# A change to a kernel

A Trainium2 kernel in raw Bass. Each change is traced through the code before it is run; then its result is given, and at the end why.

## The inputs

From the reference program:

~~~python
D_MODEL = 1024
BATCH = 1
SEQ = 256
DEPTH = 1
MEM_LEN = 256
MLA_NOPE = 128
MLA_ROPE = 64
MLA_V = 128
MLA_HEADS = D_MODEL // MLA_V
MLA_KV_RANK = 256
GLA_HEADS = 4
GLA_DK = D_MODEL // 2 // GLA_HEADS
GLA_DV = D_MODEL // GLA_HEADS
GLA_GATE_RANK = 16
GLA_GATE_NORMALIZER = 16.0
GLA_CHUNK = 64
MEM_HEADS = 4
MEM_DQK = 64
MEM_DV = D_MODEL // MEM_HEADS
N_BRANCHES = 3
D_FF = 4 * D_MODEL
ATTN_BLOCK = 128
ROPE_THETA = 10000.0
EPS = 1e-6
IN_SPLITS = (
    MLA_HEADS * (MLA_NOPE + MLA_ROPE),
    MLA_KV_RANK,
    MLA_ROPE,
    GLA_HEADS * GLA_DK,
    GLA_HEADS * GLA_DK,
    GLA_HEADS * GLA_DV,
    GLA_GATE_RANK,
    GLA_HEADS * GLA_DV,
    MEM_HEADS * MEM_DQK,
    N_BRANCHES * D_MODEL,
)
D_IN = sum(IN_SPLITS)
GRID_W = 64
CTX_LEN = 256
HEAD_DIM = 64
A_HEADS = 8
A_KV_HEADS = 2
A_GROUPS = A_HEADS // A_KV_HEADS
B_HEADS = 8
B_KV_HEADS = 2
B_GROUPS = B_HEADS // B_KV_HEADS
WINDOW = 128
BLOCK = 128
D_FF_2 = 2816
CONV_WIDTH = 3
LN_EPS = 1e-5
N_MOD = 6
def setup_inputs(seed=0):
    out = dict(first_inputs(seed))
    for name, value in second_inputs(seed + 1).items():
        if name != "x":
            out[name + "_2"] = value
    return out
def setup_inputs(seed=0):
    import zlib
    import numpy as np
    out = dict(_drawn_inputs(seed))
    spreads = {}
    factors = {'g_mix': 4.041,
     'b_gate': 8.0,
     'g_ckv': 8.0,
     'g_q_nope': 8.0,
     'g_k_nope': 8.0,
     'g_q_rope': 8.0,
     'g_k_rope': 8.0,
     'b_gla_gate': 8.0,
     'g_gla_out': 8.0,
     'g_mem': 8.0,
     'g_q_mem': 8.0,
     'g_k_mem': 8.0,
     'g_ffn': 3.334,
     'ctx_2': 8.0,
     'c_ctx_2': 6.141,
     'b_mod_2': 5.738,
     'b_in_2': 8.0,
     'attn_sink_2': 8.0,
     'q_norm_g_2': 8.0,
     'k_norm_g_2': 8.0,
     'w_branch_b_2': 2.958,
     'ln1_b_2': 2.876,
     'conv_b_2': 8.0,
     'ln2_b_2': 2.85}
    for name, (base, spread) in spreads.items():
        noise = np.random.default_rng([zlib.crc32(name.encode()), seed]).standard_normal(out[name].shape)
        drawn = base * np.exp(spread * noise) if base else spread * noise
        out[name] = jnp.asarray(drawn.astype(out[name].dtype))
    for name, factor in factors.items():
        out[name] = (out[name] * factor).astype(out[name].dtype)
    return out
~~~

## The kernel

This version passes the check below. Parts that the changes do not touch are left out, as marked.

~~~python
from contextlib import ExitStack
import numpy as np
import concourse.bass as bass
import concourse.mybir as mybir
F32 = mybir.dt.float32
F32R = mybir.dt.float32r
I32 = mybir.dt.int32
I8 = mybir.dt.int8
ALU = mybir.AluOpType
ACT = mybir.ActivationFunctionType
AX = mybir.AxisListType
P = 128
D = 1024
SEQ = 256
T = SEQ // P
KT = D // P
NEG = -1e30
EPS = 1e-6
H_MLA, NOPE, ROPE, V_MLA, KV_RANK = 8, 128, 64, 128, 256
H_GLA, DK_GLA, DV_GLA, GATE_RANK = 4, 128, 256, 16
H_MEM, DQ_MEM, DV_MEM = 4, 64, 256
# ... lines 22 to 24 left out
COL = {}
for _name, _w in WIDTHS.items():
    COL[_name] = sum(WIDTHS[n] for n in list(WIDTHS)[:list(WIDTHS).index(_name)])
HEADS, KVH, HD = 8, 2, 64
GROUP = HEADS // KVH
# ... lines 30 to 34 left out
RING = 4
UNIT = 2
COLS = 512
AHEAD = 3
class Order:
    def __init__(self, eng, sem):
        self.eng, self.sem, self.n, self.i, self.per = eng, sem, 0, None, 0
    def done(self, ins):
        self.n += 1
        ins.then_inc(self.sem, 1)
        self.eng.wait_ge(self.sem, self.n if self.i is None else self.n + self.per * self.i)
    def enter(self, i, per):
        self.i, self.per, self.n0 = i, per, self.n
# ... lines 48 to 69 left out
        self.no, self.unit, self.landed, self.cols = {}, {}, [], []
# ... lines 71 to 77 left out
        self.units = len(self.landed)
    def bank(self, name):
        return self.no[name] % 2, self.no[name] // 2
PLAN = Plan()
# ... lines 82 to 89 stand in the diff
MOD_LOOP = 3
# ... lines 91 to 93 left out
MLA_PAIRS, AB_PAIRS = H_MLA // 2, HEADS * T
AB_FILL = ["IN3", "IN4", "IN5", "IN6", "BA0", "BA1"]
AB_LAST = 2
def mla_units(j):
    return (1, 3, 4, 6, 8)[min(j, MLA_PAIRS)]
def ab_units(j):
# ... lines 100 to 106 stand in the diff
    out = ["vec.0"] + g("me", 4) + ["vec.1", "vec.2", "vec.3"] + g("h", 4) + ["aT", "z.0", "z.1", "mqT", "mkT", "ck"]
    out += attention_t("MEM", H_MEM)
    out += g("gqT", 2) + g("gkT", 2) + mod(0, 4) + g("go", 4)
    out += ["qn.0", "qn.1", "qn.2", "qn.3", "qr.0", "qr.1", "kp"] + g("kn", 4)
# ... lines 111 to 120 stand in the diff
    out = []
# ... lines 122 to 128 left out
def pairs_t(name, n, extra={}):
    out = []
    for p in range(n):
        out += [f"{name}.PT{2 * p}", f"{name}.PT{2 * p + 1}", f"{name}.O{p}"] + extra.get(p, [])
    return out
T_USE = uses(t_names())
S_USE = uses([f"MEM.{i}" for i in range(H_MEM)] + ["gla.0.0", "gla.0.1", "gla.off"]
# ... lines 136 to 150 left out
def hybrid_kernel(nc, a, out):
    ctx = ExitStack()
    with ctx:
        def sem(name):
            return ctx.enter_context(nc.semaphore(name))
        def sb(name, shape, dt=F32, room=None):
            room = base if room is None else room
            v = nc.alloc_sbuf_tensor_at(name, shape, dt, offset=room.at)
            room.take(int(np.prod(shape[1:])) * (1 if dt is I8 else 4))
            return v
        base = Room(16512)
        acc = [ctx.enter_context(nc.psum_tensor(f"acc{i}", [P, T, COLS], F32)) for i in range(2)]
        tb = [ctx.enter_context(nc.psum_tensor(f"turned{i}", [P, COLS], F32)) for i in range(2)]
# ... lines 164 to 168 left out
        lta = [sb(f"lta_{n}", [P, KT, SEQ], F32R) for n in ("hi", "lo")]
        ident = sb("ident", [P, P])
# ... lines 171 to 177 left out
        x3c = sb("x3c", [P, 16])
# ... lines 179 to 182 left out
        bias = sb("bias", [P, 2, COLS])
        wm = sb("wm", [P, KT // UNIT, UNIT, COLS])
        modrow = sb("modrow", [STRIP_ROWS, COLS])
        turn = sb("turn", [P, 2, COLS])
        prob = sb("prob", [P, 2, COLS])
        probT = sb("probT", [P, 2, COLS])
        work = sb("work", [P, T, D])
        stat = sb("stat", [P, 8, 16])
        soft = sb("soft", [P, 4, 10])
# ... lines 192 to 218 left out
        o_mla = ar(4096, T, D)
# ... lines 220 to 242 left out
        room = ar(4096, T * H_MLA, NOPE)
# ... lines 244 to 248 left out
        ltb = [sb(f"ltb_{n}", [P, KT, SEQ], F32R, shared) for n in ("hi", "lo")]
        last = shared.here()
        kvx = sb("kvx", [P, T, COLS], F32, shared)
# ... lines 252 to 257 left out
        three = later.here()
        qkv = sb("qkv", [P, T, 1536], F32, three)
        qT = [sb(f"qT_{b}", [P, HEADS // 2, SEQ], F32, three) for b in "ab"]
# ... lines 261 to 267 stand in the diff
        actT = [sb(f"act_{n}", [P, FT2, SEQ], F32R, four) for n in ("hi", "lo")]
        upv = [prob, probT]
        conv = [sb("conv", [P, 4, SEQ], F32, four)[:], work[:, 0].rearrange("p (j s) -> p j s", j=4)]
        sig = sb("sig", [P, 2, SEQ], F32, last)
        tap = sb("tap", [P, 4, 4], F32, last)
        landed = [sem(f"weights_landed{i}") for i in range(RING)]
        hi_ready, split_ready, unit_used = sem("hi_ready"), sem("split_ready"), sem("unit_used")
        panel_out = [sem(f"panel_out{i}") for i in range(2)]
        t_full = [sem(f"turned_full{i}") for i in range(2)]
        t_free = [sem(f"turned_free{i}") for i in range(2)]
        s_full = [sem(f"scores_full{i}") for i in range(2)]
        s_free = [sem(f"scores_free{i}") for i in range(2)]
        lt_hi, lt_ready = sem("stationary_hi"), sem("stationary_ready")
        soft_ready = sem("maxima_ready")
        mod_landed = [sem(f"mod_landed{i}") for i in range(KT // UNIT)]
# ... lines 283 to 292 left out
        def ev(name):
            if name not in once:
                once[name] = sem(name)
            return once[name]
# ... lines 297 to 312 left out
        def keys(eng, done, br):
            k0, x0 = 768 * br + 512, 256 * br
            for t in range(T):
                turned_keys = heads(work[:, t, 512:640], KVH)
                rope_2d(eng, done, turned_keys, heads(qkv[:, t, k0:k0 + 128], KVH), KVH, t, work[:, t, 640:1024])
                for j, src in enumerate((turned_keys, heads(kvx[:, t, x0:x0 + 128], KVH))):
                    done(eng.tensor_copy(kdup[:, j, t, :].rearrange("p (h e c) -> p h e c", e=2, c=HD),
                                         src.unsqueeze(2).broadcast_to([P, KVH, 2, HD])))
            eng.sem_inc(ev(("kA_normed", "kB_normed")[br]), 1)
        def queries(eng, done, br, t):
# ... lines 323 to 329 stand in the diff
                    (heads(kvx[:, t, 256:384], KVH), stat[:, 3, 4 + 2 * t:6 + 2 * t], "k_norm_g_2",
                     heads(qT[1][:, 2 + t, 0:128], KVH)))
        BIASED = ["G20", "G21", "G10", "G11", "G00", "G01", "CX"] + [f"IN{c}" for c in range(7)]
        STEPS = {"MEM": (0, H_MEM), "MLA": (H_MEM, H_MLA), "AB": (H_MEM + H_MLA, 2 * HEADS * T)}
        n_gate = {n: i for i, n in enumerate(BIASED)}
        def lt_done(name, g=3):
            return 4 * LT_ORDER.index(name) + g + 1
        block = ctx.enter_context(nc.Block())
        def rows(w, k):
            return w[k * UNIT * P:(k + 1) * UNIT * P, :].rearrange("(k p) n -> p k n", p=P)
        def loads_of(name, k):
            w, w2 = a["w_in"], a["w_in_2"]
            kind, c = name.rstrip("0123456789"), int("".join(ch for ch in name if ch.isdigit()) or 0)
            if kind == "MK":
                first, n = [(0, 256), (256, COLS), (256 + COLS, COLS)][c]
# ... lines 345 to 453 left out
        def _(pool):
# ... lines 455 to 522 left out
            pool.sem_inc(ev("rope_turned"), 1)
# ... lines 524 to 527 left out
            for t in range(T):
                for v, _, _, square in normed(t):
                    order.done(pool.tensor_tensor(square, v, v, ALU.mult))
                pool.sem_inc(ev("ab_sq"), 1)
            pool.wait_ge(ev("ab_inverse"), 1)
            for t in range(T):
                for v, s, gain, _ in normed(t):
# ... lines 535 to 541 stand in the diff
                queries(pool, order.done, 1, t)
            pool.sem_inc(ev("qB_normed"), 1)
            pool.sem_inc(conv_free, 2)
            def conv_product(c, i=None):
# ... lines 546 to 552 left out
                pool.tensor_tensor(lo, cv[:, 2:4], hi.bitcast(F32), ALU.subtract).then_inc(conv_mul, 1)
                pool.wait_ge(conv_mul, c + 1 + 2 * d)
                pool.sem_inc(conv_free, 1)
# ... lines 556 to 560 left out
            conv_product(10)
# ... lines 562 to 568 stand in the diff
                last = k == units_of(name) - 1
                if k == 0 and 0 in tokens:
                    pe.wait_ge(panel_out[s], cnt + 1 + dc)
                if 0 in tokens:
                    pe.wait_ge(split_ready, RING + u + 1 + du)
                for t in tokens:
                    for kk in range(UNIT):
                        tok = slice(t * P, (t + 1) * P)
                        pairs = [(1, whi), (0, whi), (0, wlo)]
                        for j, (part, w) in enumerate(pairs):
                            ins = pe.matmul(acc[s][:, t, 0:n], lhs[part][:, kt0 + kk, tok], w[:, u % RING, kk, 0:n],
                                            start=(k == 0 and kk == 0 and j == 0),
# ... lines 581 to 593 stand in the diff
                        lt_wait(new, k)
                    unit(name, k, lhs, n)
            def t_begin(name):
                b, k = T_USE[name]
                pe.wait_ge(t_free[b], k + 1)
                return tb[b], t_full[b]
            def turn_tokens(name, src, kts=KT, ready=None, per=2, groups=None, after=0):
                for g in groups or range(kts // 2):
                    if ready and g % per == 0:
                        pe.wait_ge(ev(ready), after + g // per + 1)
# ... lines 604 to 614 left out
            def attend(name, n, scores, blocks, values, fill_a=None, fill_b=None, after=None):
# ... lines 616 to 619 left out
                for i in range(n + 1):
                    if i + 1 < n:
                        score(i + 1)
                    if i < n:
# ... lines 624 to 626 left out
                        pe.wait_ge(s_free[b], k + 2)
# ... lines 628 to 634 left out
                    if i >= 1:
                        b, k = T_USE[f"{name}.PT{i - 1}"]
                        pe.wait_ge(t_free[b], k + 2)
                        bank, full = t_begin(f"{name}.O{i - 1}")
# ... lines 639 to 651 stand in the diff
                        b, k = S_USE[f"{name}.{i}"]
                        pe.wait_ge(s_free[b], k + 2)
                        bank, full = t_begin(f"{name}.PT{i}")
                        for j in range(blocks):
                            ins = pe.transpose(bank[:, P * j:P * j + P], prob[:, e, P * j:P * j + P], ident[:])
                        ins.then_inc(full, 1)
                    if p + 1 < n:
                        score(p + 1)
                    fill_units(p + 1)
                    for e in range(2):
                        b, k = T_USE[f"{name}.PT{2 * p + e}"]
# ... lines 663 to 668 stand in the diff
                bank, full = t_begin(f"mod.{c}")
# ... lines 670 to 672 left out
                for k in range(KT // UNIT):
                    pe.wait_ge(mod_landed[k], 16 * (c + 1))
                    for kk in range(UNIT):
                        kt = UNIT * k + kk
# ... lines 677 to 679 left out
                    ins.then_inc(mod_free if kt < KT - 1 else full, 1)
# ... lines 681 to 688 left out
            def lt_wait(name, g=3):
                pe.wait_ge(lt_ready, lt_done(name, g))
# ... lines 691 to 911 left out
            for c in range(2):
                for k in range(D_FF // P // UNIT):
# ... lines 914 to 925 left out
                    if c == 0 and k % 2 == 0:
                        for g in range(2):
                            b, n = T_USE[f"WU{k // 2}.{g}"]
                            pe.wait_ge(t_free[b], n + 2)
                    unit(f"WD{c}", k, ff)
            for k in range(4):
                if k == 1:
                    p, n = PLAN.bank("WD1")
                    pe.wait_ge(panel_out[p], n + 2)
                    turn_tokens("x2", x, groups=(2, 3))
# ... lines 936 to 955 stand in the diff
                            c = P * (2 * g + j)
                            ins = pe.transpose(bank[:, 256 * j + P * t:256 * j + P * t + P],
                                               work[:, t, c:c + P], ident[:])
                    ins.then_inc(full, 1)
            def turned(*names):
                for g in names:
# ... lines 962 to 970 stand in the diff
                return p // (HEADS // 2 * T), p % (HEADS // 2 * T) // T, p % T
            def ab_scores(p, banks):
                br, hp, t = ab_pair(p)
                if p == AB_PAIRS // 2:
                    turned("kB.0", "kB.1", "qB.0", "qB.1")
                return [pe.matmul(banks[e][:, :], qT[br][64 * e:64 * e + 64, hp, P * t:P * t + P],
                                  kT[br][64 * e:64 * e + 64, 2 * hp // GROUP, :], start=True, stop=True)
# ... lines 978 to 1035 stand in the diff
            for k in range(4):
                if k == 2:
                    turn_tokens("ym", ym, ready="ym_ready", per=1, groups=(2, 3))
                lt_wait("ym", k)
# ... lines 1040 to 1047 left out
                    ins.then_inc(full, 1)
            for t in range(T):
# ... lines 1050 to 1056 stand in the diff
                    turn_x3(1)
                lt_wait("x3", k // 2)
                unit("UP0", k, ltb, tokens=(0,))
            for k in range(RING):
                lt_wait("x3", 2 + k // 2)
                unit("UP0", k, ltb, tokens=(1,))
            def conv_turn(c, i=None):
                s, k = PLAN.bank(f"UP{c}")
                pe.wait_ge(panel_out[s], k + 2 + (i if i is not None else 0))
                for g in range(2):
                    b, k = T_USE[f"UP{c}.{g}"]
                    pe.wait_ge(t_free[b], k + 1 + (2 * i if i is not None else 0))
# ... lines 1069 to 1087 left out
        def last_unit(name):
            return PLAN.unit[name] + units_of(name) - 1
        @block.scalar
        def _(act):
# ... lines 1092 to 1100 left out
            def ahead(pos):
                while cursor[0] < min(pos + AHEAD, PLAN.units):
                    split(cursor[0])
                    cursor[0] += 1
# ... lines 1105 to 1111 left out
            def lt_act(name, lt, groups=range(4), before=None):
                for g in groups:
                    if before:
                        before(g)
                    b, k = T_USE[f"{name}.{g}"]
                    act.wait_ge(t_free[b], k + 2)
                    act.copy(lt[0][:, 2 * g:2 * g + 2, :].rearrange("p a b -> p (a b)"), turn[:, g % 2])\
                        .then_inc(lt_hi, 1)
# ... lines 1120 to 1144 left out
            def attend_pairs(name, n, exps, first, units, blocks, between=None, after=None):
                def exp(p):
                    for e in range(2):
                        i = 2 * p + e
                        g = STEPS[name][0] + i
                        b, _ = S_USE[f"{name}.{i}"]
                        act.wait_ge(soft_ready, g + 1)
                        exps(i, e, g % 4, sc[b]).then_inc(s_free[b], 1)
                ahead(first)
                exp(0)
                for p in range(n):
                    ahead(first + units(p))
                    if p >= 1:
                        b, k = T_USE[f"{name}.O{p - 1}"]
                        act.wait_ge(t_full[b], k + 1)
                    for e in range(2):
                        t_out(f"{name}.PT{2 * p + e}", probT[:, e, 0:P * blocks], P * blocks)
                    if between:
                        between(p)
                    if p + 1 < n:
                        exp(p + 1)
                    else:
                        ahead(first + units(n))
                    if after:
                        after(p)
# ... lines 1170 to 1346 left out
            u0 = PLAN.unit["WU1"]
# ... lines 1348 to 1362 left out
            ahead(PLAN.unit["IN0"] - 1)
# ... lines 1364 to 1370 stand in the diff
                ahead(last_unit(name) + 1)
                act.wait_ge(panel_out[s], k + 2)
                act.activation(gate2[:, :, c:c + COLS], gate2[:, :, c:c + COLS], ACT.Sigmoid).then_inc(gate_sig, 1)
# ... lines 1374 to 1376 left out
            def keys_out(br):
                for g in range(KVH):
                    t_out(f"{('kA', 'kB')[br]}.{g}", kT[br][:, g, :])
# ... lines 1380 to 1387 stand in the diff
                    act.activation(soft[:, row, 6:7], GAIN["attn_sink_2"][:, h:h + 1], ACT.Exp,
                                   bias=soft[:, row, 2:3], scale=-1.0)
                return act.activation(prob[:, slot, :], bank[:], ACT.Exp, bias=soft[:, row, 2:3],
                                      scale=HD ** -0.5, accum_out=soft[:, row, 4:5])
            def ab_between(i):
                if i == 1:
                    sqrt("ab", stat[:, 2:4, :])
            def ab_after(i):
                if i == AB_KEYS:
# ... lines 1397 to 1410 stand in the diff
            def root(name, t):
                act.wait_ge(ev(f"{name}_var"), t + 1)
                v = stat[:, 1, 3 + 2 * t:4 + 2 * t]
                act.activation(v, v, ACT.Sqrt).then_inc(ev(f"{name}_std"), 1)
            def x3_turned(t, g):
# ... lines 1416 to 1429 stand in the diff
            u0 = PLAN.unit["UP0"] - AHEAD
            ahead(u0 + 1)
# ... lines 1432 to 1479 left out
        def _(dve):
# ... lines 1481 to 1494 left out
            def ahead(pos):
                while cursor[0] < min(pos + AHEAD, PLAN.units):
                    split(cursor[0])
                    cursor[0] += 1
# ... lines 1499 to 1589 left out
            def attend(name, n, maxima, sums, weigh, at_scores, at_turn, after=None):
                def softmax(i):
# ... lines 1592 to 1595 left out
                    maxima(i, soft[:, g % 4], sc[b]).then_inc(soft_ready, 1)
                softmax(0)
                for i in range(n + 1):
                    if i + 1 < n:
                        softmax(i + 1)
                    if i >= 1:
                        b, k = S_USE[f"{name}.{i - 1}"]
                        dve.wait_ge(s_free[b], k + 2)
                        sums(i - 1, soft[:, (STEPS[name][0] + i - 1) % 4])
                    ahead(at_turn(i))
                    if i >= 1:
                        b, k = T_USE[f"{name}.O{i - 1}"]
                        dve.wait_ge(t_full[b], k + 1)
# ... lines 1609 to 1615 stand in the diff
                    for e in range(2):
# ... lines 1617 to 1637 stand in the diff
                b, k = T_USE[f"vec.{g}"]
                dve.wait_ge(t_full[b], k + 1)
                if g < 2:
                    first, n = ((0, 8), (8, 88))[g]
# ... lines 1642 to 1647 left out
                dve.sem_inc(t_free[b], 1)
# ... lines 1649 to 1758 left out
            ins.then_inc(t_free[b], 1)
            dve.wait_ge(t_free[b], k + 2)
            dve.sem_inc(ev("ck_turned"), 1)
# ... lines 1762 to 1768 left out
            def mem_maxima(i, s, bank):
                done(dve.tensor_reduce(s[:, 0:2], bank[:].rearrange("p (t k) -> p t k", t=T), AX.X, ALU.max))
# ... lines 1771 to 1776 stand in the diff
                if 1 <= i < 3:
# ... lines 1778 to 1785 left out
                    if i == 1:
                        dve.wait_ge(ev("c_sig"), 1)
                        done(dve.tensor_tensor(sic[:], sic[:], vcol[:, ROWS["c_2"][0]:ROWS["c_2"][0] + 16], ALU.mult))
                        dve.sem_inc(ev("sic_ready"), 1)
# ... lines 1790 to 1910 left out
            def mla_after(p):
# ... lines 1912 to 1918 left out
            def mix(c):
                part = slice(COLS * c, COLS * c + COLS)
                b, k = T_USE[f"MLA.O{MLA_PAIRS // 2 * (c + 1) - 1}"]
                dve.wait_ge(t_free[b], k + 2)
# ... lines 1923 to 1932 stand in the diff
            for c in range(2):
                name, part = f"WO{c}", slice(COLS * c, COLS * c + COLS)
                p = panel_wait(name)
                frees(name, dve.tensor_tensor(x[:, :, part], x[:, :, part], p[:], ALU.add))
                dve.sem_inc(ev("x1_ready"), 1)
# ... lines 1938 to 2019 left out
            def ab_step(i):
                return i // (HEADS * T), 2 * (i % (HEADS * T) // (2 * T)) + i % 2, i // 2 % T
            def ab_maxima(i, s, bank):
                br, h, t = ab_step(i)
# ... lines 2024 to 2027 left out
                if br == 0:
# ... lines 2029 to 2042 stand in the diff
                        dve.wait_ge(ev("ab_sq"), t + 1)
                        norm_sums(t)
                    var(stat[:, 2:4, :], HD).then_inc(ev("ab_var"), 1)
                elif i == 1:
                    inverse("ab", stat[:, 2:4, :])
                    dve.sem_inc(ev("ab_inverse"), 1)
                elif i == 2:
                    done(dve.scalar_tensor_tensor(x3c[:, 0:8], modc[:, 32:40], 1.0, ln1c[:, 0:8], ALU.add, ALU.mult))
                    done(dve.scalar_tensor_tensor(x3c[:, 8:16], modc[:, 32:40], 1.0, ln1c[:, 8:16], ALU.add, ALU.mult))
# ... lines 2052 to 2064 stand in the diff
                dve.wait_ge(gate_sig, 6 + 2 * br + 2)
                g = gate2[:, :, D * br + COLS * c:D * br + COLS * c + COLS]
                if br == 0:
                    frees(name, dve.tensor_tensor(ym[:, :, part], p[:], g, ALU.mult))
                else:
                    for e in range(2):
                        half = slice(256 * e, 256 * e + 256)
                        ins = dve.tensor_tensor(g[:, :, half], p[:, :, half], g[:, :, half], ALU.mult)
                        done(ins) if e == 0 else frees(name, ins)
# ... lines 2074 to 2081 stand in the diff
                lt_dve("ym", lta, groups=(2 * c, 2 * c + 1))
            def residual(src, g, t):
                part = slice(COLS * g, COLS * g + COLS)
                p = acc[PLAN.bank(f"{src}{g}")[0]]
                ins = dve.tensor_tensor(work[:, t, part], p[:, t], gate_row[:, part], ALU.mult)
                if t == T - 1:
                    frees(f"{src}{g}", ins)
                else:
                    done(ins)
                done(dve.scalar_tensor_tensor(x[:, t, part], x[:, t, part], ALPHA, work[:, t, part], ALU.mult, ALU.add))
# ... lines 2092 to 2095 left out
            def spread_of(name, t):
                v = stat[:, 1, 3 + 2 * t:4 + 2 * t]
                done(dve.bn_aggr(stat[:, 1, 2 + 2 * t:4 + 2 * t], stat[:, 4 + t, 0:12]))
                dve.tensor_scalar(v, v, 1.0, LN_EPS, ALU.mult, ALU.add).then_inc(ev(f"{name}_var"), 1)
# ... lines 2100 to 2104 left out
            def first_half(gate, src):
                panel_wait(f"{src}0")
# ... lines 2107 to 2122 stand in the diff
                part = slice(P * t, P * t + P)
                dve.tensor_tensor(ltb[1][:, 4 * g:4 * g + 4, part], turn[:, n % 2].rearrange("p (j s) -> p j s", j=4),
                                  ltb[0][:, 4 * g:4 * g + 4, part].bitcast(F32), ALU.subtract).then_inc(lt_ready, 1)
# ... lines 2126 to 2130 left out
            u0 = PLAN.unit["UP0"] - AHEAD
            ahead(u0 + 2)
# ... lines 2133 to 2145 stand in the diff
                dve.tensor_copy(tap[:].rearrange("p v (g f) -> p v g f", g=2), v).then_inc(ev("tap_ready"), 1)
            def conv_taps(c, i=None):
                d, cv = i if i is not None else 0, conv[c % 2]
                for pair in range(2):
# ... lines 2150 to 2157 left out
                    dve.sem_inc(t_free[b], 1)
                dve.sem_inc(ev("conv_sums"), 1)
            ahead(PLAN.unit["UP1"])
            u0 = PLAN.unit["UP1"]
# ... lines 2162 to 2176 left out
            for t in range(T):
# ... lines 2178 to 2184 stand in the diff
            for t in range(T):
# ... lines 2186 to 2188 left out
                else:
                    dve.wait_ge(unit_used, RING + last_unit("DN1") + 1)
# ... lines 2191 to 2222 left out
~~~

## The check

Each version is built for the chip and then run in the instruction-level simulator with its race detector on. The run must end, and the outputs must be finite and agree with the reference within bounds. A version can fail by a data race, a semaphore race, a deadlock, NaN or inf, wrong values, a read of memory that it has not written, or a refusal by the build. The simulator fills memory that was never written with NaN and refuses most reads of bytes that still belong to an earlier tile.

## Change 1, to the kernel above

~~~diff
--- before.py
+++ after.py
@@ -82,8 +82,9 @@
 def uses(names, banks=2):
     return {n: (i % banks, i // banks) for i, n in enumerate(names)}
 GATE_COLS = {"gate1": (16, ("mod.4", "mod.5")), "gate2": (40, ("mod.10", "mod.11"))}
-AB_KEYS, AB_QUERIES, AB_OUT = 5, 6, 8
-AB_GATE = 1
+AB_KEYS, AB_QUERIES = 5, 6
+AB_SPAN = 4
+AB_GATE = 4
 MOD_CTX = 4
 STRIPS = 4
 STRIP_ROWS = 32 * (STRIPS - 1) + 2
@@ -100,7 +101,7 @@
     return min((4 * KT + 2 * KT // 2) // UNIT - AB_LAST, j + 2)
 def units_done(units, total):
     return next(p for p in range(AB_PAIRS) if units(p + 1) >= total)
-IN_DONE, BA_DONE = [units_done(ab_units, 4 * c) for c in (1, 2, 3, 4)], AB_PAIRS - 1
+IN_DONE = [units_done(ab_units, 4 * c) + 1 for c in (1, 2, 3, 4)]
 def t_names():
     g = lambda n, k: [f"{n}.{i}" for i in range(k)]
     mod = lambda first, n: [f"{v}.{c}" for c in range(first, first + n) for v in ("mod", "modt")]
@@ -111,10 +112,9 @@
     out += pairs_t("MLA", MLA_PAIRS)
     out += g("y", 4) + g("hc", 4) + g("h2", 4)
     out += [f"WU{c}.{i}" for c in range(8) for i in range(2)] + g("mod", 12)[MOD_CTX:]
-    out += g("x2", 4) + g("kA", 2) + g("qA", 2)
-    out += pairs_t("AB", AB_PAIRS, {AB_GATE: g("gate1", 2), AB_KEYS: g("kB", 2), AB_QUERIES: g("qB", 2),
-                                    AB_OUT: g("oab", 4)[:2]})
-    out += g("oab", 4)[2:] + g("ym", 4) + g("x3", 4)[:2] + g("gate2", 2) + g("x3", 4)[2:]
+    out += g("x2", 4) + g("qA", 2) + g("kA", 2)
+    out += pairs_t("AB", AB_PAIRS, {AB_GATE: g("gate1", 2), AB_KEYS: g("kB", 2), AB_QUERIES: g("qB", 2)})
+    out += g("ym", 4) + g("x3", 4)[:2] + g("gate2", 2) + g("x3", 4)[2:]
     out += [f"UP{c}.{i}" for c in range(11) for i in range(2)]
     return out
 def attention_t(name, n, extra={}):
@@ -261,7 +261,8 @@
         kT = [sb(f"kT_{b}", [P, KVH, 2 * SEQ], F32, three) for b in "ab"]
         kdup = sb("kdup", [P, 2, T, KVH * 2 * HD], F32, three)
         gate2 = sb("gate2", [P, T, 2 * D], F32, three)
-        oab = sb("oab", [P, T, D], F32, three)
+        oabT = sb("oabT", [P, KT, SEQ], F32, three)
+        inverse_row = sb("inverse_row", [P, P], F32, three)
         ym = work
         four = later.here()
         lnrow = sb("lnrow", [P, 2, D], F32, four)
@@ -323,7 +324,7 @@
             src = heads(qkv[:, t, 768 * br:768 * br + 512], HEADS)
             rope_2d(eng, done, heads(work[:, t, 0:512], HEADS), src, HEADS, t, work[:, t, 640:1024])
         def normed(t):
-            room = oab[:, t, 512:1024]
+            room = oabT[:, 4 * t + 2:4 * t + 4, :].rearrange("p a b -> p (a b)")
             return ((heads(qkv[:, t, 768:1280], HEADS), stat[:, 2, 8 * t:8 * t + 8], "q_norm_g_2", heads(room, HEADS)),
                     (heads(qkv[:, t, 1280:1408], KVH), stat[:, 3, 2 * t:2 * t + 2], "k_norm_g_2",
                      heads(qT[1][:, t, 0:128], KVH)),
@@ -535,7 +536,7 @@
                     order.done(pool.tensor_tensor(v, v, s.unsqueeze(2).broadcast_to([P, v.shape[1], HD]), ALU.mult))
                     order.done(pool.tensor_tensor(v, v, GAIN[gain].unsqueeze(1).broadcast_to([P, v.shape[1], HD]), ALU.mult))
             pool.wait_ge(ev("qA_normed"), 1)
-            b, k = T_USE["qA.1"]
+            b, k = T_USE["kA.1"]
             pool.wait_ge(t_full[b], k + 1)
             keys(pool, order.done, 1)
             for t in range(T):
@@ -562,7 +563,7 @@
         @block.tensor
         def _(pe):
             pe.sem_inc(unit_used, RING)
-            def unit(name, k, lhs, n=COLS, first_kt=None, i=None, per=0, tokens=range(T)):
+            def unit(name, k, lhs, n=COLS, first_kt=None, i=None, per=0, tokens=range(T), announce=False):
                 u, (s, cnt) = PLAN.unit[name] + k, PLAN.bank(name)
                 du, dc = (per * i, per // 8 * i) if i is not None else (0, 0)
                 kt0 = UNIT * k if first_kt is None else first_kt
@@ -581,13 +582,13 @@
                                             stop=(last and kk == UNIT - 1 and j == 2))
                 if T - 1 in tokens:
                     ins.then_inc(unit_used, 1)
-                elif last and name in ("OUT1", "DN1"):
+                elif announce:
                     ins.then_inc(ev(f"{name}_first_tokens"), 1)
             def tokens_in_turn(name, lhs):
                 n = units_of(name)
                 for t in range(T):
                     for k in range(n - RING, n):
-                        unit(name, k, lhs, tokens=(t,))
+                        unit(name, k, lhs, tokens=(t,), announce=(t == 0 and k == n - 1))
             def panel(name, lhs, n=COLS, new=None):
                 for k in range(units_of(name)):
                     if new:
@@ -639,13 +640,15 @@
                         values(i - 1, bank, probT[:, (STEPS[name][0] + i - 1) % 2, :]).then_inc(full, 1)
                     if after:
                         after(i)
-            def attend_pairs(name, n, scores, blocks, values, fill_units, after=None):
+            def attend_pairs(name, n, scores, blocks, values, fill_units, after=None, fill_rest=None):
                 def score(p):
                     banks = [s_begin(f"{name}.{2 * p + e}") for e in range(2)]
                     for ins, (_, full) in zip(scores(p, [bank for bank, _ in banks]), banks):
                         ins.then_inc(full, 1)
                 score(0)
                 fill_units(0)
+                if fill_rest:
+                    fill_rest(0)
                 for p in range(n):
                     for e in range(2):
                         i = 2 * p + e
@@ -663,6 +666,8 @@
                         pe.wait_ge(t_free[b], k + 2)
                     bank, full = t_begin(f"{name}.O{p}")
                     values(p, bank).then_inc(full, 1)
+                    if fill_rest:
+                        fill_rest(p + 1)
                     if after:
                         after(p)
             def mod_panel(c):
@@ -936,20 +941,20 @@
                 lt_wait("x2", k)
                 unit("IN0", k, lta)
             panel("IN1", lta)
-            def turn_keys(br):
+            def turn_keys(br, groups=range(KVH)):
                 name = ("kA", "kB")[br]
                 pe.wait_ge(ev(f"{name}_normed"), 1)
-                for g in range(KVH):
+                for g in groups:
                     bank, full = t_begin(f"{name}.{g}")
                     for j in range(2):
                         for t in range(T):
                             ins = pe.transpose(bank[:, 256 * j + P * t:256 * j + P * t + P],
                                                kdup[:, j, t, P * g:P * g + P], ident[:])
                     ins.then_inc(full, 1)
-            def turn_queries(br):
+            def turn_queries(br, groups=range(2)):
                 name = ("qA", "qB")[br]
                 pe.wait_ge(ev(f"{name}_normed"), 1)
-                for g in range(2):
+                for g in groups:
                     bank, full = t_begin(f"{name}.{g}")
                     for j in range(2):
                         for t in range(T):
@@ -962,9 +967,10 @@
                     b, k = T_USE[g]
                     pe.wait_ge(t_free[b], k + 2)
             for k in range(4):
-                if k == 3:
+                if k == 1:
+                    turn_queries(0)
+                elif k == 3:
                     turn_keys(0)
-                    turn_queries(0)
                 unit("IN2", k, lta)
             turned("kA.0", "kA.1", "qA.0", "qA.1")
             def ab_pair(p):
@@ -978,58 +984,56 @@
                         for e in range(2)]
             def ab_values(p, bank):
                 br, hp, t = ab_pair(p)
+                group = HD * (2 * hp // GROUP)
+                for kt in range(4):
+                    v = qkv[:, kt, 768 * br + 640:768 * br + 768] if kt < 2 else \
+                        kvx[:, kt - 2, 256 * br + 128:256 * br + 256]
+                    for e in range(2):
+                        pe.matmul(bank[HD * e:HD * e + HD, 0:P], v[:, group:group + HD],
+                                  probT[:, e, P * kt:P * kt + P], start=(kt == 0), stop=(kt == 3))
+                pe.wait_ge(ev("ab_sums"), p + 1)
                 for e in range(2):
-                    for kt in range(4):
-                        v = qkv[:, kt, 768 * br + 640:768 * br + 768] if kt < 2 else \
-                            kvx[:, kt - 2, 256 * br + 128:256 * br + 256]
-                        ins = pe.matmul(bank[:, HD * e:HD * e + HD], probT[:, e, P * kt:P * kt + P],
-                                        v[:, HD * (2 * hp // GROUP):][:, 0:HD], start=(kt == 0), stop=(kt == 3))
+                    ins = pe.matmul(bank[HD * e:HD * e + HD, P:2 * P],
+                                       soft[:, (2 * p + e) % 4, 8:9].broadcast_to([P, HD]), ident[:],
+                                    start=True, stop=True)
                 return ins
-            def ab_unit(j):
+            def ab_unit(j, tokens=range(T)):
                 if j < 16:
-                    unit(AB_FILL[j // 4], j % 4, lta)
+                    unit(AB_FILL[j // 4], j % 4, lta, tokens=tokens)
                     return
-                if j == 16:
+                if j == 16 and 0 in tokens:
                     lt_wait("oab", 1)
-                unit(AB_FILL[4 + (j - 16) // 2], j % 2, ltb, first_kt=2 * (j % 2))
-            def ab_fill(p):
+                unit(AB_FILL[4 + (j - 16) // 2], j % 2, ltb, first_kt=2 * (j % 2), tokens=tokens)
+            def ab_fill(p, tokens):
                 for j in range(ab_units(p - 1) if p else 0, ab_units(p)):
-                    ab_unit(j)
-            def turn_out(first, last):
-                for g in range(first, last):
-                    bank, full = t_begin(f"oab.{g}")
-                    for kk in range(2):
-                        for t in range(T):
-                            c = P * (2 * g + kk)
-                            ins = pe.transpose(bank[:, 256 * kk + P * t:256 * kk + P * t + P], oab[:, t, c:c + P], ident[:])
-                    ins.then_inc(full, 1)
-            def gate_rows(name):
+                    ab_unit(j, tokens)
+            def gate_rows(name, groups=range(2)):
                 first, made = GATE_COLS[name]
                 turned(*made)
-                for g in range(2):
+                for g in groups:
                     bank, full = t_begin(f"{name}.{g}")
                     for j in range(4):
                         c = first + 4 * g + j
                         ins = pe.transpose(bank[:, P * j:P * j + P], modc[:, c:c + 1].broadcast_to([P, P]), ident[:])
                     ins.then_inc(full, 1)
-            def ab_between(i):
+            def ab_turn(i, g):
                 if i == AB_GATE:
-                    gate_rows("gate1")
+                    gate_rows("gate1", (g,))
                 elif i == AB_KEYS:
-                    turn_keys(1)
+                    turn_keys(1, (g,))
                 elif i == AB_QUERIES:
-                    turn_queries(1)
-                elif i == AB_OUT:
-                    turned(f"AB.O{AB_PAIRS // 2 - 1}")
-                    turn_out(0, 2)
-            attend_pairs("AB", AB_PAIRS, ab_scores, 4, ab_values, ab_fill, after=ab_between)
+                    turn_queries(1, (g,))
+            def ab_rest(p):
+                if p > 0:
+                    ab_turn(p - 1, 0)
+                ab_fill(p, (1,))
+            attend_pairs("AB", AB_PAIRS, ab_scores, 4, ab_values, lambda p: ab_fill(p, (0,)), after=lambda p: ab_turn(p, 1),
+                         fill_rest=ab_rest)
             ab_unit(18)
-            turned(f"AB.O{AB_PAIRS - 1}")
-            turn_out(2, 4)
             ab_unit(19)
-            lt_wait("oab")
             for name in ("BB0", "BB1"):
                 for k in range(2):
+                    lt_wait("oab", 2 + k)
                     if name == "BB1" and k == 1:
                         turn_tokens("ym", ym, ready="ym_ready", per=1, groups=(0, 1))
                     unit(name, k, ltb, first_kt=4 + 2 * k)
@@ -1050,7 +1054,7 @@
                 for k in range(RING):
                     if t == T - 1 and k == RING - 1:
                         turn_x3(0)
-                    unit("OUT1", k, lta, tokens=(t,))
+                    unit("OUT1", k, lta, tokens=(t,), announce=(t == 0 and k == RING - 1))
             for k in range(RING):
                 if k == RING - 1:
                     gate_rows("gate2")
@@ -1364,7 +1368,6 @@
             lt_act("x2", lta, (0, 1))
             ahead(PLAN.unit["IN0"] + 1)
             lt_act("x2", lta, (2, 3))
-            ahead(PLAN.unit["IN3"])
             def gate2_sigmoid(n):
                 name, c = f"IN{3 + n}", COLS * n
                 s, k = PLAN.bank(name)
@@ -1380,8 +1383,10 @@
             def queries_out(br):
                 for g in range(2):
                     t_out(f"{('qA', 'qB')[br]}.{g}", qT[br][:, 2 * g:2 * g + 2, :].rearrange("p a b -> p (a b)"))
+            ahead(PLAN.unit["IN2"] + 1)
+            queries_out(0)
+            ahead(PLAN.unit["IN3"])
             keys_out(0)
-            queries_out(0)
             def ab_exps(i, slot, row, bank):
                 br, h = i // (HEADS * T), 2 * (i % (HEADS * T) // (2 * T)) + i % 2
                 if br == 0:
@@ -1397,14 +1402,18 @@
                     keys_out(1)
                 elif i == AB_QUERIES:
                     queries_out(1)
-                elif i == AB_OUT:
-                    lt_act("oab", ltb, (0, 1))
                 elif i == AB_GATE:
                     gate_row_out("gate1")
+                if i % AB_SPAN == 0 and i > 0:
+                    oab_hi(i // AB_SPAN - 1)
                 if i in IN_DONE:
                     gate2_sigmoid(IN_DONE.index(i))
+            def oab_hi(g):
+                b, k = T_USE[f"AB.O{AB_SPAN * (g + 1) - 1}"]
+                act.wait_ge(t_free[b], k + 2)
+                act.copy(ltb[0][:, 2 * g:2 * g + 2, :], oabT[:, 2 * g:2 * g + 2, :]).then_inc(lt_hi, 1)
             attend_pairs("AB", AB_PAIRS, ab_exps, PLAN.unit["IN3"], ab_units, 4, ab_between, ab_after)
-            lt_act("oab", ltb, (2, 3))
+            oab_hi(3)
             ahead(PLAN.unit["OUT0"])
             lt_act("ym", lta)
             ahead(PLAN.unit["UP0"] - AHEAD)
@@ -1416,14 +1425,17 @@
                 n = 2 * t + g
                 b, k = T_USE[f"x3.{n}"]
                 act.wait_ge(t_full[b], k + 1)
-                if n >= 2:
+                if n >= T:
                     act.wait_ge(lt_ready, lt_done("x3", n - 2))
-                for j in range(4):
+                for j in range(4 if t == 0 else 2):
                     c, part = 4 * g + j, slice(P * j, P * j + P)
                     ins = act.activation(turn[:, n % 2, part], tb[b][:, part], ACT.Identity,
                                          bias=x3c[:, 8 + c:9 + c], scale=x3c[:, c:c + 1])
-                ins.then_inc(t_free[b], 1)
-                act.wait_ge(t_free[b], k + 2)
+                ins.then_inc(ev("x3_turned"), 1)
+                act.wait_ge(ev("x3_turned"), n + 1)
+                if t > 0:
+                    act.wait_ge(ev("x3_shared"), g + 1)
+                act.sem_inc(t_free[b], 1)
                 act.copy(ltb[0][:, 4 * g:4 * g + 4, P * t:P * t + P], turn[:, n % 2].rearrange("p (j s) -> p j s", j=4))\
                     .then_inc(lt_hi, 1)
             act.activation(stat[:, 0, 8:9], one_col[:], ACT.Sqrt)
@@ -1609,7 +1621,7 @@
                         weigh(i - 1, soft[:, (STEPS[name][0] + i - 1) % 4, 8:10], tb[b]).then_inc(t_free[b], 1)
                     if after:
                         after(i)
-            def attend_pairs(name, n, maxima, sums, weigh, first, units, after=None):
+            def attend_pairs(name, n, maxima, sums, weigh, first, units, after=None, early_sums=False):
                 def rows_of(p):
                     return [soft[:, (STEPS[name][0] + 2 * p + e) % 4] for e in range(2)]
                 def softmax(p):
@@ -1617,21 +1629,25 @@
                         b, k = S_USE[f"{name}.{2 * p + e}"]
                         dve.wait_ge(s_full[b], k + 1)
                         maxima(2 * p + e, rows_of(p)[e], sc[b]).then_inc(soft_ready, 1)
+                def inverses(p):
+                    for e in range(2):
+                        b, k = S_USE[f"{name}.{2 * p + e}"]
+                        dve.wait_ge(s_free[b], k + 2)
+                    r = (STEPS[name][0] + 2 * p) % 4
+                    sums(p, soft[:, r:r + 2])
                 ahead(first)
                 softmax(0)
                 for p in range(n):
+                    if early_sums:
+                        inverses(p)
                     ahead(first + units(p))
                     if p + 1 < n:
                         softmax(p + 1)
-                    for e in range(2):
-                        b, k = S_USE[f"{name}.{2 * p + e}"]
-                        dve.wait_ge(s_free[b], k + 2)
-                        sums(2 * p + e, rows_of(p)[e])
+                    if not early_sums:
+                        inverses(p)
                     b, k = T_USE[f"{name}.O{p}"]
                     dve.wait_ge(t_full[b], k + 1)
-                    for e in range(2):
-                        ins = weigh(2 * p + e, e, rows_of(p)[e][:, 8:10], tb[b])
-                    ins.then_inc(t_free[b], 1)
+                    weigh(p, rows_of(p), tb[b]).then_inc(t_free[b], 1)
                     if after:
                         after(p)
             def vectors(g):
@@ -1771,6 +1787,8 @@
                 return neg(s, 2, DQ_MEM ** -0.5)
             def sums2(i, s):
                 done(dve.reciprocal(s[:, 8:10], s[:, 4:6]))
+            def sums_of_pair(p, s):
+                done(dve.reciprocal(s[:, :, 8:10], s[:, :, 4:6]))
             def weigh2(dst, bank, r, n):
                 return dve.tensor_tensor(dst, bank[:, 0:T * n].rearrange("p (t c) -> p t c", t=T), spread(r, n), ALU.mult)
             def mem_after(i):
@@ -1923,10 +1941,13 @@
                 gate_on(f"G0{c}", o_mla)
                 done(dve.tensor_tensor(r_gla[:, :, part], r_gla[:, :, part], o_mla[:, :, part], ALU.add))
                 dve.sem_inc(ev("branches_mixed"), 1)
-            attend_pairs("MLA", MLA_PAIRS, mla_maxima, sums2,
-                         lambda i, e, r, bank: weigh2(o_mla[:, :, V_MLA * i:V_MLA * i + V_MLA],
-                                                      bank[:, 256 * e:256 * e + 256], r, V_MLA),
-                         PLAN.unit["G00"], mla_units, mla_after)
+            def mla_weigh(p, rows, bank):
+                for e in range(2):
+                    i = 2 * p + e
+                    ins = weigh2(o_mla[:, :, V_MLA * i:V_MLA * i + V_MLA], bank[:, 256 * e:256 * e + 256],
+                                 rows[e][:, 8:10], V_MLA)
+                return ins
+            attend_pairs("MLA", MLA_PAIRS, mla_maxima, sums_of_pair, mla_weigh, PLAN.unit["G00"], mla_units, mla_after)
             lt_dve("y", lta, groups=(0, 1))
             mix(1)
             lt_dve("y", lta, groups=(2, 3))
@@ -2029,14 +2050,19 @@
                     return dve.tensor_scalar(s[:, 2:3], s[:, 0:1], -HD ** -0.5, GAIN["attn_sink_2"][:, h:h + 1],
                                              ALU.mult, ALU.min)
                 return neg(s, 1, HD ** -0.5)
-            def ab_sums(i, s):
-                if ab_step(i)[0] == 0:
-                    done(dve.tensor_tensor(s[:, 4:5], s[:, 4:5], s[:, 6:7], ALU.add))
-                done(dve.reciprocal(s[:, 8:9], s[:, 4:5]))
-            def ab_weigh(i, e, r, bank):
-                br, h, t = ab_step(i)
-                c = 512 * br + HD * h
-                return dve.tensor_scalar(oab[:, t, c:c + HD], bank[:, HD * e:HD * e + HD], r[:, 0:1], None, ALU.mult)
+            def ab_sums(p, s):
+                if ab_step(2 * p)[0] == 0:
+                    done(dve.tensor_tensor(s[:, :, 4:5], s[:, :, 4:5], s[:, :, 6:7], ALU.add))
+                done(dve.reciprocal(s[:, :, 8:9], s[:, :, 4:5]))
+                dve.sem_inc(ev("ab_sums"), 1)
+            def ab_weigh(p, rows, bank):
+                br, h, t = ab_step(2 * p)
+                done(dve.tensor_copy(inverse_row[:], bank[:, P:2 * P]))
+                return dve.tensor_tensor(oabT[:, 4 * br + h // 2, P * t:P * t + P], bank[:, 0:P], inverse_row[:], ALU.mult)
+            def oab_lo(g):
+                dve.wait_ge(lt_hi, lt_done("oab", g))
+                dve.tensor_tensor(ltb[1][:, 2 * g:2 * g + 2, :], oabT[:, 2 * g:2 * g + 2, :],
+                                  ltb[0][:, 2 * g:2 * g + 2, :].bitcast(F32), ALU.subtract).then_inc(lt_ready, 1)
             def ab_after(i):
                 if i == 0:
                     for t in range(T):
@@ -2052,13 +2078,11 @@
                     done(dve.tensor_tensor(x3c[:, 8:16], x3c[:, 8:16], modc[:, 24:32], ALU.add))
                 elif i == AB_PAIRS // 2 - 1:
                     dve.wait_ge(ev("qB_normed"), 1)
-                elif i == AB_OUT:
-                    lt_dve("oab", ltb, groups=(0, 1))
+                if i % AB_SPAN == 0 and i > 0:
+                    oab_lo(i // AB_SPAN - 1)
                 if i in IN_DONE:
                     c = IN_DONE.index(i)
                     biased(f"IN{3 + c}", gate2[:, :, COLS * c:COLS * c + COLS])
-                if i == BA_DONE:
-                    merge(0, 0)
             def merge(br, c):
                 name, part = f"B{'AB'[br]}{c}", slice(COLS * c, COLS * c + COLS)
                 p = panel_wait(name)
@@ -2074,8 +2098,10 @@
                         y = ym[:, :, part][:, :, half]
                         done(dve.tensor_tensor(y, y, g[:, :, half], ALU.add))
                         dve.sem_inc(ev("ym_ready"), 1)
-            attend_pairs("AB", AB_PAIRS, ab_maxima, ab_sums, ab_weigh, PLAN.unit["IN3"], ab_units, ab_after)
-            lt_dve("oab", ltb, groups=(2, 3))
+            attend_pairs("AB", AB_PAIRS, ab_maxima, ab_sums, ab_weigh, PLAN.unit["IN3"], ab_units, ab_after,
+                         early_sums=True)
+            oab_lo(3)
+            merge(0, 0)
             merge(0, 1)
             for c in range(2):
                 merge(1, c)
@@ -2107,16 +2133,26 @@
                 for g in range(2):
                     b, k = T_USE[f"{gate}.{g}"]
                     dve.wait_ge(t_free[b], k + 2)
+                residual(src, 0, 0)
+                ahead(last_unit(f"{src}1") + 1 - AHEAD)
+                residual(src, 0, 1)
                 for t in range(T):
-                    residual(src, 0, t)
                     moments(0, t)
-                ahead(last_unit(f"{src}1") + 1 - AHEAD)
             def normalized(t):
                 spread_of("ln1", t)
                 v = inverse_spread("ln1", t)
                 for half in (slice(0, COLS), slice(COLS, D)):
                     dve.tensor_scalar(x[:, t, half], x[:, t, half], mean_of(t), v, ALU.subtract, ALU.mult)\
                        .then_inc(ev("x3_ready"), 1)
+            def x3_shared(g):
+                n = T + g
+                b, k = T_USE[f"x3.{n}"]
+                dve.wait_ge(t_full[b], k + 1)
+                for j in range(2, 4):
+                    c, part = 4 * g + j, slice(P * j, P * j + P)
+                    ins = dve.tensor_scalar(turn[:, n % 2, part], tb[b][:, part], x3c[:, c:c + 1], x3c[:, 8 + c:9 + c],
+                                            ALU.mult, ALU.add)
+                ins.then_inc(ev("x3_shared"), 1)
             def x3_low(t, g):
                 n = 2 * t + g
                 dve.wait_ge(lt_hi, lt_done("x3", n))
@@ -2133,13 +2169,15 @@
             x3_low(0, 0)
             dve.wait_ge(unit_used, RING + last_unit("OUT1") + 1)
             residual("OUT", 1, 1)
+            ahead(u0 + 3)
             x3_low(0, 1)
-            ahead(u0 + 3)
             moments(1, 1)
             normalized(1)
             ahead(u0 + 4)
-            x3_low(1, 0)
-            x3_low(1, 1)
+            for g in range(2):
+                x3_shared(g)
+            for g in range(2):
+                x3_low(1, g)
             def taps(c, i=None):
                 v = ccol[:].rearrange("p v (g f) -> p v g f", g=2)
                 v = v[:, :, :, 2 * c:2 * c + 2] if i is None else v[:, :, :, bass.ds(4 * i + 2 * c, 2)]
@@ -2178,7 +2216,7 @@
                 for g in range(2):
                     part = slice(COLS * g, COLS * g + COLS)
                     for i, op in enumerate((ALU.mult, ALU.add)):
-                        ahead(PLAN.unit["DN0"] + 3 + 2 * t + g)
+                        ahead(PLAN.unit["DN0"] + 5 + 2 * t + g)
                         done(dve.tensor_tensor(x[:, t, part], x[:, t, part], lnrow[:, i, part], op))
             dve.sem_inc(ev("x3_residual"), 1)
             first_half("gate2", "DN")
~~~

### Trace

1. Inventory, in diff order.
- Constants: `AB_GATE` goes 1 to 4, `AB_SPAN = 4` is new, `AB_OUT` and `BA_DONE` go, `IN_DONE` gains 1.
- `t_names`: qA precedes kA, and the oab names go.
- SBUF: `oabT` replaces `oab`, `inverse_row` (512 B) is new, and `normed` scratch moves into `oabT`.
- Pool waits for kA.1.
- PE: `announce`, `fill_rest`, early `turn_queries(0)`, transposed `ab_values` with an `ab_sums` wait, token-split fills, and per-group `oab` waits.
- ACT: `queries_out(0)` moves earlier, `oab_hi` is new, and `x3_turned` does two of four blocks for t=1.
- DVE: early paired sums, `ab_weigh`, `oab_lo`, later merge, reordered `first_half`, `x3_shared`, and moved `ahead` calls.

2. Do tile names match issue order? For p=4, PE issues PT8, PT9, score(5), O4, then `fill_rest(5)` turns gate1.0, and `after(4)` turns gate1.1. The list gives O4, gate1.0, gate1.1. p=5 gives kB.0/1 and p=6 gives qB.0/1. For p=0 and p=15 no extra name appears. The order agrees.

3. Do the fills still match? `ab_units(p)=min(18,p+2)`: fill 0 takes units 0,1, fill 7 takes unit 8, fill 15 unit 16 and fill 16 unit 17. Token 0 runs before O(p), token 1 after it, in separate `acc[s][:, t]` slices. Only token 1 raises `unit_used`, after both. `IN_DONE` becomes 2, 6, 10, 14. IN3 is released at i=2 and its bank is reused by IN5 at unit 8, during PE pair 6. The count holds.

4. Can ring credit deadlock? At pair p, DVE splits through first+p+4 and needs unit first+p used. That unit's second token is in `fill_rest(p-1)`, after O(p-2). O(p-2) needs `ab_sums` p-1, which `inverses(p-2)` already supplied. ACT needs only unit p-1 for its corresponding call before exp(p). `inverses(p)` waits for exp(p), whose maxima were issued in DVE pair p-1. No cycle appears.

5. Is `ab_values` right? The stationary operand is [128 keys, 64], the moving one [128 keys, 128 queries], and the output is partitions 64e to 64e+63, columns 0:128. The e=0 and e=1 groups are interleaved but occupy different quadrants. The Trainium skill's PSUM page says `first_mm` clears bits only in the bank and quadrants written, so neither group erases the other. The inverse matmuls start after both stop at kt=3 and cannot disturb finished data. Their result is s[q] on every partition, since rhs is `ident`.

6. Is the soft row right? `STEPS["AB"][0]` is 12, so 12+2p+e and 2p+e agree modulo 4. PE waits `ab_sums >= p+1`, raised after `done(dve.reciprocal(...))`. Row reuse at p+2 follows `weigh(p)`, which waited for O(p)'s `t_full`. That closes write-after-read.

7. Can `inverse_row` be overwritten while read? The product of pair p raises O(p)'s `t_free`. PE needs that for PT(2p+3) on the same bank when no extra name intervenes, or for the extra tile otherwise, before O(p+1). DVE's next copy follows O(p+1)'s `t_full`. The chain closes it. The product has one PSUM input, `bank[:, 0:P]`, so it is legal.

8. Is `oabT` complete at each split? Pair p writes block 4*(p//8)+(p%8)//2, token p%2. Pairs 0 to 3 fill blocks 0,1; 4 to 7 fill 2,3; 12 to 15 fill 6,7. `oab_hi(g)` waits for O3, O7, O11 or O15. The squares sit in blocks 2,3 and 6,7; DVE sums them after pair 0, before pair 4 overwrites any. BB waits for groups 2 and 3, and `oab_lo(3)` precedes `merge(0, 0)`, so BB0's bank release is reachable.

9. Does turning qA early hang? ACT's `ahead(PLAN.unit["IN2"] + 1)` supplies through IN2+3, needing IN1's last unit only. After `queries_out(0)`, `ahead(IN3)` needs IN2+2, which PE runs before turning kA. DVE's code that makes `qA_normed` is left out, so its position is not settled here. Pool's kA.1 wait follows both turns, as PE completes in program order.

10. Do the remaining count moves close? `announce` fires for token 0 of the last unit, as before for OUT1. `first_half` still releases its panel at token 1. `ahead(DN0 + 5 + 2*t + g)` ends splitting through DN0+10 and needs DN0+6 used; ACT's matching calls are left out. `MLA` paired sums read rows 0,1 or 2,3, matching its start of 4.

11. Who reads the x3 tile? For n=2, ACT waits `t_full[b]` and `lt_ready`, then runs j=0,1: `act.activation(turn[:, n % 2, part], tb[b][:, part], ...)`. DVE waits the same `t_full[b]`, then runs j=2,3: `dve.tensor_scalar(turn[:, n % 2, part], tb[b][:, part], ...)`. SBUF columns are 0:256 against 256:512, disjoint. `tb[b]` is [P, 512] fp32, exactly 2 KiB: one bank, all four quadrants on both engines.

12. Does anything separate those reads? ACT waits `x3_shared >= g+1` only after its activations, to protect the copy and `t_free`. DVE never waits `x3_turned`. ACT's `lt_ready` for n=2 asks for x3 group 0, which DVE raised before `normalized(1)`. Thus the tile's full signal can release both engines together, and n=3 has the same shape. Disjoint columns do not help: the Trainium skill's PSUM page states that a ScalarE read and a VectorE read of one bank and quadrant collide, reads against reads included, and may return wrong data.

13. Does reuse of `turn` add another fault? For n=2, slot 0 was read by `x3_low(0,0)`; ACT waits its `lt_ready`, and DVE is past ACT's earlier copy through `lt_hi`. ACT's new copy waits both producers. Those bytes are ordered; only the bank reads are not.

14. The strongest finding is the unordered ACT and DVE access to x3.2 and x3.3. The hidden `qA_normed` position and the ahead calls remain lesser hang risks. The forecast is a PSUM bank conflict in the second token's x3 evacuation, with doubt about whether the detector counts two reads.

Verdict before the run: it fails with a data race (chance of passing: 42 in 100).

### Result

The version failed with a data race.

~~~text
PsumBankConflict: PSUM bank conflict (core 0): Activation READ(turned1) and the earlier DVE READ(turned1) both use PSUM bank 5, partitions 0-31, and nothing orders them: the earlier instruction is DVE instruction #849 and engine Activation is only synchronized with DVE instructions through #845.
Prior Instruction I-9173 : DVE TensorScalarPtr out=[dt.float32@turn_70_set+384:[[1024, 128], [1, 128]]] in=[dt.float32@turned1_set+384:[[512, 128], [1, 128]], dt.float32@x3c_63_set+3:[[16, 128], [1, 1]], dt.float32@x3c_63_set+11:[[16, 128], [1, 1]]] op0=AluOpType.mult reverse0=False op1=AluOpType.add reverse1=False apply_transpose=False is_tensor_scalar_addr=False is_scalar_tensor_tensor=False is_tensor_tensor_scan=False negate_second_output=False  update:S[x3_shared]++1
Current Instruction I-6804 : ACT Activation wait:S[stationary_ready]>=33 out=[dt.float32@turn_70_set:[[1024, 128], [1, 128]]] in=[dt.float32@turned1_set:[[512, 128], [1, 128]], dt.float32@x3c_63_set+8:[[16, 128], [1, 1]], dt.float32@x3c_63_set:[[16, 128], [1, 1]], 0] func=ActivationFunctionType.Identity 
~~~

## Trying a fix

Steps 11 and 12 found it. The message's `Activation` read of `turned1` is the j=0,1 half of x3.2 in `x3_turned`, and DVE #849 is the last product of `x3_shared`; ordering stops at #845. One wait on `x3_turned` in `x3_shared` serves both x3.2 and x3.3.

~~~diff
--- before.py
+++ after.py
@@ -2149,4 +2149,5 @@
                 b, k = T_USE[f"x3.{n}"]
                 dve.wait_ge(t_full[b], k + 1)
+                dve.wait_ge(ev("x3_turned"), n + 1)
                 for j in range(2, 4):
                     c, part = 4 * g + j, slice(P * j, P * j + P)
~~~

ACT raises `x3_turned` to n+1 on completing its half, so DVE reads second, and ACT releases the bank only after `x3_shared`. ACT's own start needs `lt_ready` of x3 group n-2, which DVE raised earlier, so no cycle shows. The fourth `x3_turned` increment follows ACT's wait for the first `x3_shared`. Remaining doubt: left-out ACT code between its two halves, and the moved `ahead` calls near DN0, which the stop may have hidden. Chance of passing: 77 in 100.

The patched version passed the check.

The pass confirms that ordering DVE's half behind ACT's through `x3_turned` removes the conflict and closes no cycle in the simulator; the patched version was not run on a chip. The patch cures the fault for x3.2 and x3.3 alike. It keeps the split of the products but gives up their overlap within one tile, which a single shared bank does not allow. The forecast's doubts about left-out ACT code and the `ahead` calls did not come true.

## Why change 1 failed

The rule comes from the Trainium skill's PSUM page: two engines may not use one bank and quadrant with nothing ordering them, reads included. Before the change ACT alone read all four blocks of each x3 tile, so no second engine's read met its reads there. A chip would be harmed too where the reads overlap: the page reports `PSUM_COLLISION` and mostly wrong data.

The trace in hindsight. Steps 11 and 12 decided it: one 2 KiB bank for both readers, and no wait between their reads. The doubt in step 14 whether two reads count is settled: they do. Steps 9 and 10 left `qA_normed` and ACT's `ahead` calls to left-out lines; the patched version keeps those parts and ends, so in the simulator neither hangs. The n=3 conflict that step 12 adds was never reported, because the check stopped at the n=2 pair; the patched version orders both pairs.

To carry over. When a change splits the evacuation of one PSUM tile between ScalarE and VectorE, check for a wait between their accesses of that bank and quadrant before looking at columns; a wait placed only before the later SBUF copy does not order the PSUM reads.
